# A change to a kernel

A Trainium2 kernel in raw Bass. Each change is traced through the code before it is run; then its result is given, and at the end why.

## The inputs

From the reference program:

~~~python
D_MODEL = 2048
BATCH = 1
SEQ = 512
DEPTH = 2
N_MIXERS = 4
MIX_WIDTH = D_MODEL
GROUP_WIDTH = MIX_WIDTH // N_MIXERS
HEAD_DIM = 128
N_HEADS = GROUP_WIDTH // HEAD_DIM
GLA_DK = HEAD_DIM // 2
GLA_DV = HEAD_DIM
GLA_RANK = 16
GLA_GATE_NORM = 16.0
GLA_CHUNK = 64
SWA_KV_HEADS = N_HEADS // 2
SWA_WINDOW = 128
DIFF_DQK = HEAD_DIM // 2
DIFF_BLOCK = 128
GDN_CONV = 4
GDN_CHUNK = 64
NORM_EPS = 1e-6
PROJ_SIZES = (
    N_HEADS * GLA_DK, N_HEADS * GLA_DK, N_HEADS * GLA_DV, GLA_RANK, GROUP_WIDTH,
    N_HEADS * HEAD_DIM, SWA_KV_HEADS * HEAD_DIM, SWA_KV_HEADS * HEAD_DIM, GROUP_WIDTH,
    N_HEADS * 2 * DIFF_DQK, N_HEADS * 2 * DIFF_DQK, N_HEADS * HEAD_DIM, GROUP_WIDTH,
    3 * GROUP_WIDTH, N_HEADS, N_HEADS, GROUP_WIDTH,
)
PROJ_WIDTH = 7192
kernel_name = "hybrid_parallel_heads_gla_swa_diff_gdn"
_drawn_inputs = setup_inputs
def setup_inputs(seed: int = 0) -> dict:
    key = jax.random.key(seed)
    ks = jax.random.split(key, 20)
    f32 = jnp.float32
    nrm = lambda k, shape: jax.random.normal(k, shape, f32)
    dt = jnp.exp(jax.random.uniform(ks[17], (DEPTH, N_HEADS), f32) * (math.log(0.1) - math.log(0.001)) + math.log(0.001))
    return {
        'x': nrm(ks[0], (BATCH, SEQ, D_MODEL)),
        'norm_g': 1.0 + 0.02 * nrm(ks[1], (DEPTH, D_MODEL)),
        'w_in': nrm(ks[2], (DEPTH, D_MODEL, PROJ_WIDTH)) * D_MODEL ** -0.5,
        'w_out': nrm(ks[3], (DEPTH, MIX_WIDTH, D_MODEL)) * MIX_WIDTH ** -0.5,
        'gla_w_lr2': nrm(ks[4], (DEPTH, GLA_RANK, N_HEADS * GLA_DK)) * GLA_RANK ** -0.5,
        'gla_b_lr2': 0.1 * nrm(ks[5], (DEPTH, N_HEADS * GLA_DK)),
        'gla_norm_g': 1.0 + 0.02 * nrm(ks[6], (DEPTH, GLA_DV)),
        'swa_q_norm_g': 1.0 + 0.02 * nrm(ks[7], (DEPTH, HEAD_DIM)),
        'swa_k_norm_g': 1.0 + 0.02 * nrm(ks[8], (DEPTH, HEAD_DIM)),
        'swa_sinks': nrm(ks[9], (DEPTH, N_HEADS)),
        'diff_q_norm_g': 1.0 + 0.02 * nrm(ks[10], (DEPTH, DIFF_DQK)),
        'diff_k_norm_g': 1.0 + 0.02 * nrm(ks[11], (DEPTH, DIFF_DQK)),
        'diff_lambda': 0.1 * nrm(ks[12], (DEPTH, 4, DIFF_DQK)),
        'diff_subln_g': 1.0 + 0.02 * nrm(ks[13], (DEPTH, HEAD_DIM)),
        'gdn_conv_w': nrm(ks[14], (DEPTH, GDN_CONV, 3 * GROUP_WIDTH)) * GDN_CONV ** -0.5,
        'gdn_A_log': jnp.log(jax.random.uniform(ks[15], (DEPTH, N_HEADS), f32, 1.0, 16.0)),
        'gdn_dt_bias': dt + jnp.log(-jnp.expm1(-dt)),
        'gdn_norm_g': 1.0 + 0.02 * nrm(ks[16], (DEPTH, HEAD_DIM)),
    }
def setup_inputs(seed=0):
    import zlib
    import numpy as np
    out = dict(_drawn_inputs(seed))
    spreads = {}
    factors = {'gla_b_lr2': 3.2,
     'gla_norm_g': 6.782,
     'swa_q_norm_g': 8.0,
     'swa_k_norm_g': 8.0,
     'diff_q_norm_g': 8.0,
     'diff_k_norm_g': 8.0,
     'diff_lambda': 4.35,
     'diff_subln_g': 8.0,
     'gdn_norm_g': 7.168,
     'swa_sinks': 64.0}
    for name, (base, spread) in spreads.items():
        noise = np.random.default_rng([zlib.crc32(name.encode()), seed]).standard_normal(out[name].shape)
        drawn = base * np.exp(spread * noise) if base else spread * noise
        out[name] = __import__('jax').numpy.asarray(drawn.astype(out[name].dtype))
    for name, factor in factors.items():
        out[name] = (out[name] * factor).astype(out[name].dtype)
    return out
~~~

## The kernel

This version passes the check below. Parts that the changes do not touch are left out, as marked.

~~~python
import math
from contextlib import ExitStack
import concourse.bass as bass
import numpy as np
from concourse import mybir
F32 = mybir.dt.float32
F32R = mybir.dt.float32r
U8 = mybir.dt.uint8
ALU = mybir.AluOpType
ACT = mybir.ActivationFunctionType
AX = mybir.AxisListType
P = 128
DEPTH, SEQ, D_MODEL = 2, 512, 2048
TILES = SEQ // P
KT = D_MODEL // P
GW = 512
HEADS, HD, DK = 4, 128, 64
CH = 64
# ... lines 19 to 38 left out
SLOT = dict(dq=4, dk=5, dv=8, dz=3, bz=4, az=5, aq=6, av=7, bq=11, bkv=9, cq=3, ck=11, cv=12, cz=5)
# ... lines 40 to 47 left out
PC = dict(norm=0, y=16, gq_b=32, gk_b=33, gq_c=34, gk_c=35, conv=36)
# ... lines 49 to 54 left out
class Steps:
    def __init__(self, sem, steps, before=0):
        self.sem, self.steps, self.before = sem, steps, before
        self.place = {s: i + 1 for i, s in enumerate(steps)}
        assert len(self.place) == len(steps)
        self.given = 0
    def at(self, layer, step):
        return layer * len(self.steps) + (self.before + self.place[step])
    def before_layer(self, layer):
        return layer * len(self.steps) + self.before
    def one(self, step):
        assert self.steps[self.given % len(self.steps)] == step, (self.steps[self.given % len(self.steps)], step)
        self.given += 1
        return 1
def names(fmt, *ranges):
    out = [""]
    for r in ranges:
        out = [f"{a}{'.' if a else ''}{x}" for a in out for x in r]
    return [fmt + x for x in out] if fmt else out
T = range(TILES)
H = range(HEADS)
# ... lines 76 to 96 left out
def gdn_dve():
    y = "y0 y1 y2 y3".split()
    out = ["0.kn", "1.kn"] + [f"{t}.dx{h}" for t in (0, 1) for h in H]
    for u in TWOS:
# ... lines 101 to 105 left out
        out += [f"{t}.nt{h}" for t in (a, b) for h in H] + [f"{a}.qk", f"{b}.qk", f"u{u}.up", f"u{u}.first"]
        out += [f"u{u}.{x}{i}" for i in SUBST for x in ("row", "part", "sum")]
        out += [f"u{u}.in{i}" for i in range(P // BLK)] + [f"{a}.vn", f"{a}.r"]
        out += [f"{a-1}.{x}" for x in y] if u else [f"{t}.g3" for t in T]
        out += [f"u{u}.xt", f"{b}.vn", f"u{u}.x", f"{a}.qn"]
        out += [f"u{u}.tt1", f"{b}.r", f"{b}.qn"] + ([f"{a}.{x}" for x in "rn0 rn1 rn2 rn qs".split()] if u else []) + [f"{a}.w"]
        out += ([f"{a}.s{h}" for h in range(3)] if u else []) + [f"{a}.s", f"{a}.o"]
        out += [f"{a+2}.dx{h}" for h in H] if u + 1 < len(TWOS) else []
        out += [f"{t}.{x}" for t in (a, b) for x in ("redq", "cq")]
        out += [f"{b}.{x}" for x in "rn0 rn1 rn2 rn qs".split()] + [f"{a}.redo", f"{a}.mo"] + ([f"{a+2}.kn"] if u + 1 < len(TWOS) else []) + [f"{b}.w"]
# ... lines 116 to 127 stand in the diff
        out += ([f"{t-1}.pv"] if t else []) + [f"{t}.{x}" for x in "s0 s1 pt0 pt1".split()]
    return out + [f"{TILES-1}.pv"]
def swa_act():
    return [f"{t}.{x}" for t in T for x in ("gate p0 p1 p2 p3 es" if t else "gate p0 p1 p2 p3 es PT0").split()]
def swa_dve():
    out = []
    for t in T:
        out += [f"{t}.{x}" for x in ("b0 b1 b2 b3" if t == 0 else "b0 b1 b2 b3 cm").split()]
        out += [f"{t}.{x}" for x in "mx mxs nm es g3 den rd".split()]
        out += [f"{t}.{x}" for x in ("PT1 y0 y1 y2 y3" if t == 0 else "PTp PTo y0 y1 y2 y3").split()]
# ... lines 138 to 144 left out
LONG_STAGES = {3: 20, 2: 19}
# ... lines 146 to 161 left out
def dif_dve():
    out = []
    for t in reversed(T):
        redo, y = ([f"{t+1}.redo"], [f"{t+1}.y{h}" for h in H]) if t < TILES - 1 else ([], [])
# ... lines 166 to 176 left out
def hybrid_trunk(nc, x, wstream, wsmall, pcol, prow, wlr, cf, masks, out, rows, hops):
    ctx = ExitStack()
    with ctx:
        def sb(name, shape, dt=F32):
            return ctx.enter_context(nc.sbuf_tensor(name, shape, dt))
        def sem(name):
            return ctx.enter_context(nc.semaphore(name))
# ... lines 184 to 206 left out
        eps_t = sb("eps_t", [P, 1])
        xr = sb("xr", [P, TILES, BLK])
        xr_half = sb("xr_half", [P, TILES])
        def slot(n):
            return slots[:, n - FIRST_SLOT]
# ... lines 212 to 217 left out
        def unit(n, k):
            return slot(n)[:, k].rearrange("p (h c) -> p h c", h=HEADS)
        gen = [general[:, i].rearrange("p (h c) -> p h c", h=HEADS) for i in range(2)]
        ident = cf_sb[:, 0:128]
        upto, after, upto_all, after_all = (cf_sb[:, 128 * i:128 * i + 128] for i in range(1, 5))
# ... lines 223 to 236 left out
        banks = ctx.enter_context(nc.psum_tensor("mix", [P, 4, GW], F32))
        mix = [banks[:, i] for i in range(4)]
        mh = [m.rearrange("p (h c) -> p h c", h=HEADS) for m in mix]
# ... lines 240 to 252 left out
        Y7 = slot(7)[CH:P, 2].rearrange("p (n c) -> p n c", n=8)
# ... lines 254 to 257 left out
        gs = [dict(ss=general[:, 0, 64 * i:64 * i + 8], lnk=general[:, 0, 64 * i + 8:64 * i + 12],
                   rk=general[:, 0, 64 * i + 12:64 * i + 16], irk=general[:, 0, 64 * i + 16:64 * i + 20],
                   nb=general[:, 0, 64 * i + 20:64 * i + 24], cq=general[:, 0, 64 * i + 24:64 * i + 28],
                   redo=general[:, 0, 64 * i + 28:64 * i + 32], mo=general[:, 0, 64 * i + 32:64 * i + 36])
              for i in range(2)]
# ... lines 263 to 272 stand in the diff
        W = dict(QT=slot(QT_SLOT), KT=s6[:, 0:1024].rearrange("p (g n) -> p g n", g=2), GATE=unit(6, 3),
                 SB=s7[:, 0:1024].rearrange("p (h c) -> p h c", h=HEADS),
                 PT=s7[:, 1024:2048].rearrange("p (h c) -> p h c", h=HEADS))
        turned_piece = dict(k0=smT[:, 0:256], k1=smT[:, 256:512])
        RQ = general[:, 0].rearrange("p (g c) -> p g c", c=DK)
        rsc_q = small[:, :, :].rearrange("p t c -> p (t c)")
        f10 = [slot(10)[:, i] for i in range(4)]
        Z = dict(S=((f10[0], f10[1]), (f10[2], f10[3])), WT=(unit(4, 0), unit(4, 1)), OS=unit(4, 2), SQO=unit(4, 3),
# ... lines 281 to 283 left out
                 GATE=unit(13, 0))
        rrow = slot(13)[:, 3]
        ss, rs = stat[:, 0:16], stat[:, 16:32]
        sa, sb2, sc, sd, se = (stat[:, 32 + 4 * i:36 + 4 * i] for i in range(5))
# ... lines 288 to 308 left out
        xres_in, xout = [sem(f"xres_in{n}") for n in T], sem("xout")
# ... lines 310 to 326 left out
        X_ACT = Steps(sem("x_act"), ["hi0", "hi1", "sq0", "sq1"] + [f"{s}{k}" for k in range(2, KT) for s in ("hi", "sq")])
        X_DVE = Steps(sem("x_dve"), [f"lo{k}" for k in range(6)] + ["pair0", "lo6", "g0"] + [f"lo{k}" for k in range(7, 10)] +
                      ["pair1", "four1", "g1", "lo10", "lo11"] + ["pair2"] + [f"lo{k}" for k in range(12, 16)] +
                      ["four2", "g2", "pair3", "four3", "g3"])
        S_PE = Steps(sem("setup_pe"), ["rsum", "small", "dec", "yT"])
        CZ_DVE = Steps(sem("cz_turned"), [f"t{t}" for t in range(TILES - 1, 0, -1)])
        Y_DVE = Steps(sem("y_turned"), [f"{c}{r}{f}" for c in Y_TURNED for r in range(P // BLK) for f in range(P // BLK)])
        BZ_DVE = Steps(sem("bz_turned"), [f"t{t}" for t in T])
        G_ACT = Steps(sem("swa_norm_act"), SWA_NORM_ACT)
        G_DVE = Steps(sem("swa_norm_dve"), SWA_NORM_DVE)
        S_ACT = Steps(sem("setup_act"), ["lnr", "rrow", "half", "eb", "aab", "ea", "la", "A", "L", "LT", "decs"] +
                      [f"yhi{k}" for k in range(3 * HEADS)] + ["yhiA", "yhiB"])
        S_DVE = Steps(sem("setup_dve"), ["smT", "xr", "turned", "ba", "b1", "beta", "nbeta", "av", "sp",
                                                                    "glog", "gA", "zero_tt"] +
                      [f"ylo{k}" for k in range(3 * HEADS)] + ["yloA", "yloB"])
        CONV_DVE = Steps(sem("conv_dve"), [x for c in ("dq", "dk", "dv") for b in range(5)
                                           for x in ([f"{c}{b}{s}" for s in ("t2", "t1", "t0")] if b < 4 else []) +
                                           ([f"{c}{b-1}mul"] if b else [])])
        CONV_ACT = Steps(sem("conv_act"), [x for c in ("dq", "dk", "dv")
                                           for x in [f"{c}{b}t3" for b in range(4)] + [f"{c}{b}" for b in range(4)]])
# ... lines 347 to 355 stand in the diff
        T_DVE = Steps(sem("turned_dve"), names("", T, TURNED))
        Q_ACT = Steps(sem("scaled_act"), [f"q{t}" for t in T])
        N_ACT = Steps(sem("norm_act"), names("", T, NORM_ACT))
        N_DVE = Steps(sem("norm_dve"), names("", T, NORM_DVE))
        back = list(reversed(T))
        C_PE = Steps(sem("dif_pe"), dif_pe())
        C_ACT = Steps(sem("dif_act"), dif_act())
        C_DVE = Steps(sem("dif_dve"), dif_dve())
# ... lines 364 to 397 left out
        def _(pool):
            pool.sem_inc(ws_ready, 1)
            pool.memset(zeros[:, :], 0.0).then_inc(zeros_done, 1)
            def masks():
# ... lines 402 to 405 left out
                pool.tensor_copy(m_upto, upto).then_inc(masks_done, 1)
# ... lines 407 to 445 left out
        def _(pe):
# ... lines 447 to 467 left out
            def project(l, q, kt0, kts, act_kt, turned=False, ahead=None, mixer=None, stages=1, skip=0,
                        spread=1.0, last_of=True):
                slots_n, given = int(spread * 2 * (kts - skip)), 0
                for k in range(kts):
                    if ahead:
                        ahead(k)
                    n = l * LAYER_KTS + kt0 + k
                    if n == 0:
                        first_tile()
                        continue
                    hi, lo = w_hi[:, n // 2 % HI, n % 2], w_lo[:, n % RING]
                    pe.wait_ge(w_ready, l * LAYER_KTS + (kt0 + k + 1))
                    for b in range(4):
                        if k == 0:
                            pe.wait_ge(acc_free, acc_free_value(l, q, b))
                        c = slice(b * P, b * P + P)
                        a = act_kt + k
                        if turned:
                            terms = [(hi[:, c], actT_hi[:, a]), (hi[:, c], actT_lo[:, a]), (lo[:, c], actT_hi[:, a])]
                        else:
                            terms = [(actT_hi[:, a, c], hi), (actT_hi[:, a, c], lo), (actT_lo[:, a, c], hi)]
                        for i, (lhsT, rhs) in enumerate(terms):
                            last = nc.tensor.matmul(acc[b][:, :], lhsT, rhs, start=(k == 0 and i == 0),
                                                    stop=(k == kts - 1 and i == 2))
                        if b == 3:
                            last.then_inc(kt_done, 1)
                        elif k == kts - 1:
                            last.then_inc(acc_ready, 1)
                        if mixer and b % 2 and k >= skip:
                            n = 2 * (k - skip) + b // 2 + 1
                            while given * slots_n < n * stages and given < stages:
                                next(mixer, None)
                                given += 1
                assert not mixer or given == stages
                if mixer and last_of:
                    for _ in mixer:
                        pass
# ... lines 505 to 601 left out
                    if b < TILES - 1:
                        products(b, 1, U["KE"][1], U["W"], "s")
                    products(b, 0, U["QK"][1], U["W"], "o")
                    yield
# ... lines 606 to 612 stand in the diff
                nc.tensor.matmul(mix[1][:, 0:256], smT[:, t * P:t * P + P], wlr_sb[:, :],
                                 start=True, stop=True).then_inc(A_PE.sem, A_PE.one(f"{t}.u"))
                yield
                pe.wait_ge(A_DVE.sem, A_DVE.at(l, f"{t}.gl"))
                for part in ("GH", "GL"):
                    last = nc.tensor.matmul(mix[0][:, 0:256], V["UPTO"], V[part],
                                            start=(part == "GH"), stop=(part == "GL"))
# ... lines 620 to 634 stand in the diff
                        r = slice(CH * j, CH * j + CH)
                        o = slice(DK * (h % 2), DK * (h % 2) + DK)
                        last = nc.tensor.matmul(mh[j][o, h // 2], V["KI"][r, DK * h:DK * h + DK],
# ... lines 638 to 655 stand in the diff
                def values(t):
                    n = min(t, 1) + 1
                    if t:
                        pe.wait_ge(B_DVE.sem, B_DVE.at(l, f"{t}.PTo"))
                    else:
                        pe.wait_ge(B_ACT.sem, B_ACT.at(l, f"{t}.PT0"))
                        pe.wait_ge(B_DVE.sem, B_DVE.at(l, f"{t}.PT1"))
                    for h in H:
                        for m in range(n):
                            last = nc.tensor.matmul(mh[2][:, h], W["PT"][:, h, P * m:P * m + P],
# ... lines 666 to 670 left out
                else:
                    yield
                    pe.wait_ge(A_DVE.sem, A_DVE.at(l, f"{TILES-1}.y3"))
# ... lines 674 to 677 left out
                else:
                    pe.wait_ge(B_DVE.sem, B_DVE.at(l, f"{t-1}.y3"))
# ... lines 680 to 698 left out
            def dif(l, t):
# ... lines 700 to 703 left out
                def long_scores(g):
# ... lines 705 to 708 left out
                    else:
                        pe.wait_ge(B_DVE.sem, B_DVE.at(l, f"{TILES-1}.y3"))
# ... lines 711 to 738 left out
                        last = nc.tensor.transpose(mh[2][:, h], Z["S"][h // 2][0][:, 256 * (h % 2):256 * (h % 2) + P],
                                                   ident)
# ... lines 741 to 781 left out
            def x_sums(l):
                if l == 0:
                    pe.wait_ge(consts_in, 16)
                pe.wait_ge(X_DVE.sem, X_DVE.at(l, "g3"))
                nc.tensor.matmul(mix[1][:, :], ones, sumsq, start=True, stop=True) \
                    .then_inc(S_PE.sem, S_PE.one("rsum"))
            def turn_y(l):
                pe.wait_ge(C_DVE.sem, C_DVE.at(l, "0.y3"))
# ... lines 790 to 792 left out
            for l in range(DEPTH):
# ... lines 794 to 808 left out
                def decay_ready(k, l=l):
                    if k == 8:
                        pe.wait_ge(S_DVE.sem, S_DVE.at(l, "gA"))
                        gl = glog[:, :, :].rearrange("p t h -> p (t h)")
                        for i, w in enumerate((upto_all, after_all, ones)):
                            last = nc.tensor.matmul(mix[3][:, 16 * i:16 * i + 16], w, gl, start=True, stop=True)
                        last = nc.tensor.matmul(mix[2][0:TILES * HEADS, 0:P], gl, upto_all, start=True, stop=True)
                        last.then_inc(S_PE.sem, S_PE.one("dec"))
                project(l, 2, 2 * KT, KT, 0, turned=True, ahead=decay_ready)
                delta = gdn(l)
                project(l, 3, 3 * KT, KT, 0, mixer=delta, stages=GDN_STAGES["dz"], skip=8,
                        last_of=False)
                for t in T:
# ... lines 822 to 828 stand in the diff
                            yield from swa(l, t)
                    project(l, 12 + i, (12 + i) * KT, KT, 0, mixer=both(), stages=(13, 13)[i], skip=(2, 0)[i],
                            spread=(0.95, 0.85)[i])
                for n in T:
                    def y_ready(k, n=n, l=l):
# ... lines 834 to 837 left out
                    project(l, 14 + n, IN_KTS + 12 * n, 12, 0, turned=True, ahead=y_ready, mixer=dif(l, TILES - 1 - n),
                            stages=(LONG_STAGES[3], LONG_STAGES[2], 9, 8)[n], skip=(2 if n == 0 else 0),
                            spread=(1.0, 0.8, 0.8, 0.6)[n])
# ... lines 841 to 846 left out
        def _(act):
            act.sem_inc(acc_free, 4)
            act.sem_inc(xout, 1)
            def take_out(l, c, banks=range(4)):
                q = CHUNKS.index(c)
                for b in banks:
                    wait_acc(act, l, q, b, q * KT + KT - 1)
# ... lines 854 to 856 left out
            def rms(l, St, t, ln, r, src, dst, scale, ready):
                ready()
                nc.scalar.activation(dst, src, ACT.Ln, bias=eps_t[:, :], scale=scale).then_inc(St.sem, St.one(ln))
                act.wait_ge(St.sem, St.at(l, ln))
                nc.scalar.activation(dst, dst, ACT.Exp, scale=-0.5).then_inc(St.sem, St.one(r))
# ... lines 862 to 871 left out
            def x_square(l, k):
                if k >= 8 and k % 4 == 0:
                    act.wait_ge(X_DVE.sem, X_DVE.at(l, f"g{k//4-2}"))
                nc.scalar.activation(sq[:, k % 8], xT[:, k], ACT.Square).then_inc(X_ACT.sem, X_ACT.one(f"sq{k}"))
# ... lines 876 to 879 left out
            def x_scale(l):
# ... lines 881 to 885 left out
                nc.scalar.activation(rrow, rrow, ACT.Exp, scale=-0.5).then_inc(*s("rrow"))
# ... lines 887 to 914 left out
            for l in range(DEPTH):
                act.dma_start(wlr_sb[:, :], wlr[l:l + 1].rearrange("a r n -> (a r) n")).then_inc(wlr_in, 16)
                x_scale(l)
                def conv_gate(c):
# ... lines 919 to 921 left out
                    for b in range(4):
                        act.wait_ge(acc_free, acc_free_after(l, q, b))
                        nc.scalar.activation(slot(CONV[c])[:, b], slot(SLOT[c])[:, b], ACT.Copy,
                                             scale=pcv(l, PC["conv"] + 4 * (4 * q + b) + 3)) \
# ... lines 926 to 940 left out
                    .then_inc(S_ACT.sem, S_ACT.one("eb"))
# ... lines 942 to 967 left out
                def out_scale(t):
# ... lines 969 to 972 left out
                    nc.scalar.activation(mo, mo, ACT.Exp, scale=-0.5).then_inc(D_ACT.sem, D_ACT.one(f"{t}.ro"))
                def gdn():
                    w = lambda st, step: act.wait_ge(st.sem, st.at(l, step))
                    s = lambda step: (D_ACT.sem, D_ACT.one(step))
                    def natural(t):
                        G = gs[t % 2]
                        w(D_DVE, f"{t}.kn")
                        nc.scalar.activation(U["SQ"][:, 4:8], U["KE"][t % 2], ACT.Square).then_inc(*s(f"{t}.sqk"))
                        w(D_DVE, f"{t}.dx3")
                        nc.scalar.activation(U["EX"][t % 2], U["EX"][t % 2], ACT.Exp).then_inc(*s(f"{t}.ex"))
# ... lines 983 to 986 left out
                        nc.scalar.activation(G["rk"], G["lnk"], ACT.Exp, scale=-1.0).then_inc(*s(f"{t}.rk"))
                        nc.scalar.activation(G["irk"], G["lnk"], ACT.Exp, scale=0.5).then_inc(*s(f"{t}.irk"))
                    def q_squares(t):
                        w(D_DVE, f"{t}.qn")
                        nc.scalar.activation(U["QN"][t], U["QN"][t], ACT.Square).then_inc(*s(f"{t}.sqq"))
                    for u in TWOS:
# ... lines 993 to 1009 left out
                        for i in range(GAP):
                            yield
                            if u == 0 and i < TILES:
                                if i == 0:
                                    act.wait_ge(acc_free, acc_free_after(l, CHUNKS.index("dz"), 3))
                                nc.scalar.activation(slot(SLOT["bz"])[:, i], slot(SLOT["dz"])[:, i], ACT.Tanh) \
                                    .then_inc(*s(f"{i}.gate"))
# ... lines 1017 to 1021 left out
                        nc.scalar.activation(Y7, end_pt[CH:P], ACT.Copy).then_inc(*s(f"u{u}.y7"))
                        nc.scalar.activation(two_tt[0:CH, :, 0:CH], end_fin[0:CH], ACT.Copy).then_inc(*s(f"u{u}.tt0"))
# ... lines 1024 to 1026 left out
                        nc.scalar.activation(two_tt[0:CH, :, CH:P], end_pt[0:CH], ACT.Copy).then_inc(*s(f"u{u}.tt2"))
# ... lines 1028 to 1031 left out
                        nc.scalar.activation(U["W"], U["QS"][0], ACT.Square).then_inc(*s(f"{a}.sqo"))
# ... lines 1033 to 1037 left out
                        nc.scalar.activation(U["W"], U["QS"][1], ACT.Square).then_inc(*s(f"{b}.sqo"))
                        yield
                delta = gdn()
                for c, n in GDN_STAGES.items():
                    for _ in range(n - 1):
                        next(delta)
                    if c == "bz":
                        act.wait_ge(D_DVE.sem, D_DVE.at(l, f"{TILES-1}.g3"))
                    if c == "aq":
                        act.wait_ge(D_DVE.sem, D_DVE.at(l, f"{TILES-1}.qk"))
# ... lines 1048 to 1055 left out
                def swa_inverse(c, r, width=HD):
# ... lines 1057 to 1060 left out
                    nc.scalar.activation(r, r, ACT.Exp, scale=-0.5).then_inc(G_ACT.sem, G_ACT.one(f"r{c}"))
                for t in T:
                    w = lambda st, s, t=t: act.wait_ge(st.sem, st.at(l, f"{t}.{s}"))
                    s = lambda step, t=t: (A_ACT.sem, A_ACT.one(f"{t}.{step}"))
                    w(A_PE, "u")
                    nc.scalar.activation(V["T0"], mix[1][:, 0:256], ACT.Abs).then_inc(*s("abs"))
                    w(A_ACT, "abs")
                    nc.scalar.activation(V["T0"], V["T0"], ACT.Exp, scale=-1.0).then_inc(*s("e"))
                    w(A_ACT, "e")
                    nc.scalar.activation(V["T0"], V["T0"], ACT.Ln, bias=1.0).then_inc(*s("l"))
                    w(A_PE, "cum")
                    nc.scalar.activation(V["EB"], mix[0][:, 0:256], ACT.Exp, scale=1.0 / 16).then_inc(*s("eb"))
                    nc.scalar.activation(V["ENB"], mix[0][:, 0:256], ACT.Exp, scale=-1.0 / 16).then_inc(*s("enb"))
                    gz = slot(SLOT["az"])[:, t].rearrange("p (h c) -> p h c", h=HEADS)
# ... lines 1075 to 1089 stand in the diff
                        swa_inverse("k", rsb_k)
                        act.wait_ge(G_DVE.sem, G_DVE.at(l, "tq"))
                        for h in H:
                            nc.scalar.activation(W["QT"][:, h], W["QT"][:, h], ACT.Copy, scale=pcv(l, PC["gq_b"])) \
                                .then_inc(G_ACT.sem, G_ACT.one(f"gq{h}"))
                        act.wait_ge(Y_DVE.sem, Y_DVE.at(l, f"dz{P//BLK-1}{P//BLK-1}"))
                    take_out(l, CHUNKS[8 + t])
                    if CHUNKS[8 + t] == "bq":
                        act.wait_ge(acc_free, acc_free_after(l, CHUNKS.index("bq"), 3))
                        for m in T:
# ... lines 1100 to 1109 left out
                    if CHUNKS[8 + t] == "bkv":
                        act.wait_ge(acc_free, acc_free_after(l, CHUNKS.index("bkv"), 3))
                        act.wait_ge(A_DVE.sem, A_DVE.at(l, f"{t}.ki"))
# ... lines 1113 to 1115 left out
                def y_hi(k):
                    act.wait_ge(kt_done, kt_value(l, IN_KTS - KT + k))
# ... lines 1118 to 1126 left out
                def squares(t):
# ... lines 1128 to 1130 left out
                    nc.scalar.activation(general[:, 0], slot(SLOT["ck"])[:, t], ACT.Square).then_inc(*s("ck"))
# ... lines 1132 to 1149 left out
                def scaled_q(t):
                    act.wait_ge(hop_q, 64 * (TILES * l + t + 1))
                    nc.scalar.activation(slot(SLOT["cq"])[:, t].rearrange("p (h b c) -> p h b c", h=HEADS, c=BLK),
                                         ws[:, :].rearrange("p (b h c) -> p h b c", h=HEADS, c=BLK), ACT.Copy,
                                         scale=pcv(l, PC["gq_c"])).then_inc(Q_ACT.sem, Q_ACT.one(f"q{t}"))
                act.wait_ge(acc_free, acc_free_after(l, CHUNKS.index("ck"), 3))
                act.wait_ge(A_DVE.sem, A_DVE.at(l, f"{TILES-1}.y3"))
                squares(0)
                inverses(0)
                for t in T:
                    w = lambda st, s, t=t: act.wait_ge(st.sem, st.at(l, f"{t}.{s}"))
                    s = lambda step, t=t: (B_ACT.sem, B_ACT.one(f"{t}.{step}"))
                    if t:
                        act.wait_ge(B_DVE.sem, B_DVE.at(l, f"{t-1}.g3"))
                    nc.scalar.activation(W["GATE"], slot(SLOT["bz"])[:, t].rearrange("p (h c) -> p h c", h=HEADS),
                                         ACT.Tanh).then_inc(*s("gate"))
# ... lines 1166 to 1181 left out
                    nc.scalar.activation(sd, sd, ACT.Exp).then_inc(*s("es"))
# ... lines 1183 to 1216 left out
                for t in back:
# ... lines 1218 to 1242 left out
                    if t == 0:
# ... lines 1244 to 1246 left out
                        nc.scalar.activation(actT_hi[:, 3 * HEADS:KT, P:SEQ], Z["YT"], ACT.Copy,
                                             scale=pcv(l, PC["y"] + 3 * HEADS)) \
# ... lines 1249 to 1273 left out
        def _(dve):
# ... lines 1275 to 1329 left out
            def gate(St, l, t, Zs, tmp):
# ... lines 1331 to 1352 left out
            for l in range(DEPTH):
# ... lines 1354 to 1426 left out
                dve.wait_ge(S_ACT.sem, S_ACT.at(l, "eb"))
# ... lines 1428 to 1471 left out
                def gdn_out(t):
                    gz = slot(SLOT["dz"])[:, t].rearrange("p (h c) -> p h c", h=HEADS)
# ... lines 1474 to 1530 left out
                            dve.scalar_tensor_tensor(U["S"][:, h], U["S"][:, h], decs[:, 2, t, h:h + 1], mh[1][:, h],
                                                     ALU.mult, ALU.add).then_inc(*gi(f"{t}.{('s0', 's1', 's2', 's')[h]}"))
                    else:
                        dve.tensor_copy(U["S"], mh[1]).then_inc(*gi(f"{t}.s"))
                def outputs(t):
                    gw(D_PE, f"{t}.o")
                    if t:
                        gw(D_DVE, f"{t}.qs")
                        dve.tensor_tensor(U["QS"][t % 2], mh[0], U["QS"][t % 2], ALU.add).then_inc(*gi(f"{t}.o"))
                    else:
                        dve.tensor_copy(U["QS"][0], mh[0]).then_inc(*gi(f"{t}.o"))
# ... lines 1542 to 1567 left out
                for u in TWOS:
# ... lines 1569 to 1589 left out
                    dve.tensor_copy(XT2, mh[1]).then_inc(*gi(f"u{u}.xt"))
# ... lines 1591 to 1598 left out
                    dve.tensor_copy(two_tt[CH:P, :, CH:P], end_fin[CH:P]).then_inc(*gi(f"u{u}.tt1"))
# ... lines 1600 to 1624 left out
                dve.wait_ge(D_DVE.sem, D_DVE.at(l, f"{TILES-1}.y3"))
                dve.memset(V["S"][:, 0], 0.0).then_inc(A_DVE.sem, A_DVE.one("zero_s"))
                dve.memset(V["AT"], 0.0).then_inc(A_DVE.sem, A_DVE.one("zero_a"))
                dve.tensor_copy(V["UPTO"], upto).then_inc(A_DVE.sem, A_DVE.one("upto"))
# ... lines 1629 to 1657 left out
                def dif_queries():
                    dve.wait_ge(G_ACT.sem, G_ACT.at(l, "rc"))
                    q = slot(SLOT["cq"]).rearrange("p t (g c) -> p (t g) c", c=DK)
                    dve.tensor_tensor(q, q, cols(rsc_q, n=DK), ALU.mult).then_inc(G_DVE.sem, G_DVE.one("nc"))
# ... lines 1662 to 1667 left out
                def turn_bz(t, rows):
                    dve.wait_ge(B_DVE.sem, B_DVE.at(l, f"{t}.y3"))
# ... lines 1670 to 1677 left out
                def turn_blocks(c, rows):
                    src = slot(SLOT[c]).rearrange("p t (h c) -> p t h c", h=HEADS)
                    dst = slot(Y_TURNED[c]).rearrange("p h (t c) -> p t h c", t=TILES)
                    for r in rows:
                        rs_ = slice(BLK * r, BLK * r + BLK)
                        for f in range(P // BLK):
# ... lines 1684 to 1689 stand in the diff
                    q, k = slot(SLOT["aq"])[:, t, 0:256], slot(SLOT["aq"])[:, t, 256:512]
                    w(A_ACT, "l")
                    dve.scalar_tensor_tensor(V["G"], mix[1][:, 0:256], 0.0, V["T0"], ALU.min, ALU.subtract) \
                        .then_inc(*s("g"))
                    w(A_DVE, "g")
                    dve.tensor_copy(V["GH"], V["G"]).then_inc(*s("gh"))
                    w(A_DVE, "gh")
                    dve.tensor_tensor(V["GL"], V["G"], V["GH"].bitcast(F32), ALU.subtract).then_inc(*s("gl"))
                    w(A_ACT, "enb")
                    if t == 0:
                        dve.wait_ge(acc_free, acc_free_after(l, CHUNKS.index("av"), 3))
                    dve.scalar_tensor_tensor(V["QD"], V["EB"], DK ** -0.5, q, ALU.mult, ALU.mult).then_inc(*s("qd"))
# ... lines 1702 to 1708 stand in the diff
                            dve.transpose(turned[cs, :, rows], both[rows, :, cs]).then_inc(*s(f"qk{r}{c}"))
                    grown = V["EB"].rearrange("p (q c) -> p q c", q=2)
                    for j in range(2):
                        for c in QUADS:
                            rows, cs = slice(CH * j + BLK, CH * j + CH), slice(BLK * c, BLK * c + BLK)
                            dve.transpose(V["EBT"][cs, j], grown[rows, :, cs]).then_inc(*s(f"d{j}{c}"))
                    w(A_PE, "a")
                    for i in range(2):
                        plain()
                        dve.copy_predicated(V["AT"][:, i::2], heads(m_upto)[:, 0:2], mh[3 - i][:, i::2]) \
                            .then_inc(*s(f"at{i}"))
                    w(A_PE, "us")
                    w(A_DVE, "at1")
                    for j in range(2):
                        old, new = V["S"][:, (2 * t + j) % 3], V["S"][:, (2 * t + j + 1) % 3]
                        if j:
                            w(A_DVE, "s01")
                        dve.tensor_tensor(new, mh[j][:, 0:2], old, ALU.add).then_inc(*s(f"u{j}"))
                        w(A_DVE, f"u{j}")
# ... lines 1728 to 1742 stand in the diff
                        dve.reduce_sum(rsb_q, W["QT"].rearrange("p t (h c) -> p (t h) c", h=HEADS), AX.X) \
                            .then_inc(G_DVE.sem, G_DVE.one("redq"))
                    elif t == 1:
                        swa_queries()
                    elif t == 2:
                        swa_keys()
                        dve.wait_ge(G_ACT.sem, G_ACT.at(l, f"sc{TILES-1}"))
                        dve.reduce_sum(rsc_q, slot(SLOT["bq"]).rearrange("p t (g c) -> p (t g) c", c=DK), AX.X) \
# ... lines 1751 to 1760 left out
                def sums(t):
                    s = lambda step: (N_DVE.sem, N_DVE.one(f"{t}.{step}"))
                    dve.wait_ge(N_ACT.sem, N_ACT.at(l, f"{t}.ck"))
                    dve.reduce_sum(ss[:, 0:8], RQ, AX.X).then_inc(*s("redc"))
                def normalise(t):
# ... lines 1766 to 1768 left out
                    dve.tensor_tensor(v, v, cols(rs[:, 0:8], n=DK), ALU.mult).then_inc(*s("ck"))
# ... lines 1770 to 1782 left out
                for t in T:
# ... lines 1784 to 1799 left out
                    dve.reduce_max(sa, W["SB"][:, :, 0:P], AX.X).then_inc(*s("mx"))
                    w(B_DVE, "mx")
                    dve.tensor_tensor(sa, sa, prow_all[:, l, PR["sink"]:PR["sink"] + 4], ALU.max).then_inc(*s("mxs"))
                    w(B_DVE, "mxs")
                    dve.tensor_scalar(sb2, sa, -1.0, None, ALU.mult).then_inc(*s("nm"))
# ... lines 1805 to 1808 left out
                    gz = slot(SLOT["bz"])[:, t].rearrange("p (h c) -> p h c", h=HEADS)
# ... lines 1810 to 1818 left out
                    if t:
                        turned = banks[:, 0:2].rearrange("p b (h c) -> p (b h) c", h=2)[:, :, 0:P]
                        dve.tensor_tensor(W["PT"][:, :, 0:P], turned, heads(after_all), ALU.mult).then_inc(*s("PTp"))
                        dve.tensor_tensor(W["PT"][:, :, P:2 * P], turned, heads(upto_all), ALU.mult).then_inc(*s("PTo"))
# ... lines 1823 to 1837 left out
                def turn_cz(t):
                    dve.wait_ge(C_DVE.sem, C_DVE.at(l, f"{t}.y3"))
# ... lines 1840 to 1863 left out
                    dve.reduce_sum(ss[:, 0:4], Z["SQO"], AX.X).then_inc(C_DVE.sem, C_DVE.one(f"{t}.redo"))
                def dif_out(t):
                    gz = slot(SLOT["cz"])[:, t].rearrange("p (h c) -> p h c", h=HEADS)
# ... lines 1867 to 1871 left out
                for t in back:
# ... lines 1873 to 1880 left out
                                dve.scalar_tensor_tensor(Z["S"][g][m][:, 256 * i:256 * i + n],
                                                         dist[:, 384 - P * t:384 - P * t + n], -SLOPES_C[h],
                                                         mix[2 * g + m][:, 256 * i:256 * i + n], ALU.mult, ALU.add) \
# ... lines 1884 to 1898 left out
                            dve.scalar_tensor_tensor(Z["S"][g][0][:, c], Z["S"][g][1][:, c], stat[:, 24 + h:25 + h],
                                                     Z["S"][g][0][:, c], ALU.mult, ALU.add).then_inc(*s(f"w{h}"))
# ... lines 1901 to 1926 left out
                    def long_weights(h):
                        S = [a[:, h, 0:n] for a in Z["LONG_S"]]
# ... lines 1929 to 1938 left out
                    for h in H if t >= TWO_HEADS else ():
                        S = [a[:, h] for a in Z["LONG_S"]]
# ... lines 1941 to 1956 left out
                    gz = slot(SLOT["cz"])[:, t].rearrange("p (h c) -> p h c", h=HEADS)
# ... lines 1958 to 2056 left out
~~~

## The check

Each version is built for the chip and then run in the instruction-level simulator with its race detector on. The run must end, and the outputs must be finite and agree with the reference within bounds. A version can fail by a data race, a semaphore race, a deadlock, NaN or inf, wrong values, a read of memory that it has not written, or a refusal by the build. The simulator fills memory that was never written with NaN and refuses most reads of bytes that still belong to an earlier tile.

## Change 1, to the kernel above

~~~diff
--- before.py
+++ after.py
@@ -116,12 +116,26 @@
         out += [f"{a}.{x}" for x in y] + ([f"{b}.s{x}" for x in ("0", "1", "2", "")] if b < TILES - 1 else [])
         out += [f"{b}.o"] + ([f"{b+2}.dx{h}" for h in H] + [f"{b+2}.kn"] if u + 1 < len(TWOS) else [])
     return out + [f"{TILES-1}.{x}" for x in ["redo", "mo"] + y]
-GLA_PE = "u cum a us o".split()
-GLA_ACT = "abs e l eb enb gate sqo0 sqo1 lno ro".split()
 QUADS = range(P // BLK)
-GLA_DVE = ("g gh gl qd ki".split() + [f"qk{r}{c}" for r in QUADS for c in QUADS] +
-           [f"d{j}{c}" for j in range(2) for c in QUADS] +
-           "at0 at1 u0 s00 s01 u1 s10 s11 g3 redo y0 y1 y2 y3".split())
+def gla_pe():
+    out = []
+    for t in T:
+        out += [f"{t}.u", f"{t}.cum"] + ([f"{t-1}.o"] if t else []) + [f"{t}.a", f"{t}.us"]
+    return out + [f"{TILES-1}.o"]
+def gla_act():
+    out = []
+    for t in T:
+        out += [f"{t}.{x}" for x in "abs e l eb enb gate".split()]
+        out += [f"{m}.{x}" for m in ([t - 1] if t else []) + ([t] if t == TILES - 1 else []) for x in "sqo0 sqo1 lno ro".split()]
+    return out
+def gla_dve():
+    out = []
+    for t in T:
+        out += [f"{t}.{x}" for x in "g gh gl qd ki".split() + [f"qk{r}{c}" for r in QUADS for c in QUADS]]
+        out += [f"{t}.d{j}{c}" for j in range(2) for c in QUADS] + [f"{t}.at0", f"{t}.at1"]
+        out += [f"{t}.{x}" for x in "u0 s00 s01 u1 s10 s11".split()] + ([f"{t-1}.redo"] + [f"{t-1}.y{h}" for h in H] if t else [])
+        out += [f"{t}.g3"]
+    return out + [f"{TILES-1}.{x}" for x in "redo y0 y1 y2 y3".split()]
 def swa_pe():
     out = []
     for t in T:
@@ -263,10 +277,10 @@
         s12 = slot(12).rearrange("p a b -> p (a b)")
         s13 = slot(13).rearrange("p a b -> p (a b)")
         V = dict(T0=s12[:, 128:384], G=s12[:, 384:640], EB=s12[:, 640:896],
-                 ENB=s12[:, 896:1152], EBT=s12[:, 0:128].rearrange("p (j q c) -> p j q c", j=2, q=2),
+                 ENB=s13[:, 512:768], EBT=s12[:, 0:128].rearrange("p (j q c) -> p j q c", j=2, q=2),
                  QD=s13[:, 0:256], KI=s13[:, 256:512],
                  GH=halves[:, 0:256], GL=halves[:, 256:512], UPTO=halves[:, 512:640],
-                 QKT=s12[:, 1536:2048], GATE=unit(13, 3), SQO=gen[1], AT=gen[0],
+                 QKT=(s12[:, 1536:2048], s12[:, 1024:1536]), GATE=unit(13, 3), SQO=gen[1], AT=gen[0],
                  S=s13[:, 768:1536].rearrange("p (s p2 c) -> p s p2 c", s=3, p2=2))
         s6 = slot(6).rearrange("p a b -> p (a b)")
         s7 = slot(7).rearrange("p a b -> p (a b)")
@@ -347,9 +361,9 @@
         D_PE = Steps(sem("gdn_pe"), gdn_pe())
         D_ACT = Steps(sem("gdn_act"), gdn_act())
         D_DVE = Steps(sem("gdn_dve"), gdn_dve())
-        A_PE = Steps(sem("gla_pe"), names("", T, GLA_PE))
-        A_ACT = Steps(sem("gla_act"), names("", T, GLA_ACT))
-        A_DVE = Steps(sem("gla_dve"), ["zero_s", "zero_a", "upto"] + names("", T, GLA_DVE))
+        A_PE = Steps(sem("gla_pe"), gla_pe())
+        A_ACT = Steps(sem("gla_act"), gla_act())
+        A_DVE = Steps(sem("gla_dve"), ["zero_s", "zero_a", "upto"] + gla_dve())
         B_PE = Steps(sem("swa_pe"), swa_pe())
         B_ACT = Steps(sem("swa_act"), swa_act())
         B_DVE = Steps(sem("swa_dve"), swa_dve())
@@ -606,7 +620,7 @@
             def gla(l, t):
                 yield
                 if t:
-                    pe.wait_ge(A_DVE.sem, A_DVE.at(l, f"{t-1}.y3"))
+                    pe.wait_ge(A_DVE.sem, A_DVE.at(l, f"{t-1}.u1"))
                 else:
                     pe.wait_ge(D_DVE.sem, D_DVE.at(l, f"{TILES-1}.y3"))
                 pe.wait_ge(wlr_in, l * 16 + 16)
@@ -620,15 +634,26 @@
                 last.then_inc(A_PE.sem, A_PE.one(f"{t}.cum"))
                 yield
                 yield
+                def from_state(t):
+                    pe.wait_ge(A_DVE.sem, A_DVE.at(l, f"{t}.s11"))
+                    for h in H:
+                        b, p = slice(DK * (h % 2), DK * (h % 2) + DK), h // 2
+                        for j in range(2):
+                            r = slice(CH * j, CH * j + CH)
+                            last = nc.tensor.matmul(mh[3 - h % 2][r, h ^ 1], V["QKT"][t % 2][b, P * p + CH * j:P * p + CH * j + CH],
+                                                    V["S"][b, (2 * t + j) % 3, p], start=False, stop=h > 1)
+                    last.then_inc(A_PE.sem, A_PE.one(f"{t}.o"))
                 pe.wait_ge(A_DVE.sem, A_DVE.at(l, f"{t}.qk33"))
                 plain()
+                if t:
+                    from_state(t - 1)
                 for p in range(2):
                     for j in range(2):
                         for i in range(2):
                             r, c = slice(CH * j, CH * j + CH), slice(P * p + CH * j, P * p + CH * j + CH)
                             b, h = slice(DK * i, DK * i + DK), 2 * p + i
-                            last = nc.tensor.matmul(mh[3 - i][r, h, r], V["QKT"][b, 256 + c.start:256 + c.stop],
-                                                    V["QKT"][b, c], start=True, stop=True)
+                            last = nc.tensor.matmul(mh[3 - i][r, h, r], V["QKT"][t % 2][b, 256 + c.start:256 + c.stop],
+                                                    V["QKT"][t % 2][b, c], start=True, stop=True)
                 last.then_inc(A_PE.sem, A_PE.one(f"{t}.a"))
                 for h in H:
                     for j in range(2):
@@ -638,18 +663,15 @@
                                                 slot(SLOT["av"])[r, t, HD * h:HD * h + HD], start=True, stop=True)
                 last.then_inc(A_PE.sem, A_PE.one(f"{t}.us"))
                 yield
-                pe.wait_ge(A_DVE.sem, A_DVE.at(l, f"{t}.s11"))
+                yield
+                pe.wait_ge(A_DVE.sem, A_DVE.at(l, f"{t}.at1"))
+                if t:
+                    pe.wait_ge(A_DVE.sem, A_DVE.at(l, f"{t-1}.y3"))
                 for h in H:
-                    nc.tensor.matmul(mh[3 if h % 2 else 1][:, h], V["AT"][:, h],
+                    nc.tensor.matmul(mh[3 - h % 2][:, h ^ 1], V["AT"][:, h],
                                      slot(SLOT["av"])[:, t, HD * h:HD * h + HD], start=h < 2, stop=False)
-                for h in H:
-                    b, p = slice(DK * (h % 2), DK * (h % 2) + DK), h // 2
-                    o = mh[3 if h % 2 else 1]
-                    for j in range(2):
-                        r = slice(CH * j, CH * j + CH)
-                        last = nc.tensor.matmul(o[r, h], V["QKT"][b, P * p + CH * j:P * p + CH * j + CH],
-                                                V["S"][b, (2 * t + j) % 3, p], start=False, stop=h > 1)
-                last.then_inc(A_PE.sem, A_PE.one(f"{t}.o"))
+                if t == TILES - 1:
+                    from_state(t)
                 yield
             def swa(l, t):
                 kv = slot(SLOT["bkv"])
@@ -822,7 +844,7 @@
                     project(l, 4 + t, (4 + t) * KT, KT, 0, mixer=delta, stages=GDN_STAGES[CHUNKS[4 + t]],
                             last_of=t == TILES - 1)
                 for t in T:
-                    project(l, 8 + t, (8 + t) * KT, KT, 0, mixer=gla(l, t), stages=6, skip=1, spread=0.75)
+                    project(l, 8 + t, (8 + t) * KT, KT, 0, mixer=gla(l, t), stages=7, skip=1, spread=0.87)
                 for i in range(2):
                     def both(l=l, i=i):
                         for t in (2 * i, 2 * i + 1):
@@ -1075,15 +1097,19 @@
                     nc.scalar.activation(V["GATE"], gz, ACT.Tanh).then_inc(*s("gate"))
                     if t == TILES - 1:
                         swa_inverse("c", rsc_q, DK)
-                    w(A_PE, "o")
-                    for i in range(2):
-                        nc.scalar.activation(V["SQO"][:, i::2], mh[1 + 2 * i][:, i::2], ACT.Square) \
-                            .then_inc(*s(f"sqo{i}"))
-                    w(A_DVE, "redo")
-                    nc.scalar.activation(sa, ss[:, 0:4], ACT.Ln, bias=eps_t[:, :], scale=1.0 / HD) \
-                        .then_inc(*s("lno"))
-                    w(A_ACT, "lno")
-                    nc.scalar.activation(sa, sa, ACT.Exp, scale=-0.5).then_inc(*s("ro"))
+                    for m in ([t - 1] if t else []) + ([t] if t == TILES - 1 else []):
+                        if m < t:
+                            act.wait_ge(A_DVE.sem, A_DVE.at(l, f"{t}.at1"))
+                        else:
+                            act.wait_ge(A_PE.sem, A_PE.at(l, f"{m}.o"))
+                        for i in range(2):
+                            nc.scalar.activation(V["SQO"][:, i::2], mh[3 - i][:, 1 - i::2], ACT.Square) \
+                                .then_inc(A_ACT.sem, A_ACT.one(f"{m}.sqo{i}"))
+                        act.wait_ge(A_DVE.sem, A_DVE.at(l, f"{m}.redo"))
+                        nc.scalar.activation(sa, ss[:, 0:4], ACT.Ln, bias=eps_t[:, :], scale=1.0 / HD) \
+                            .then_inc(A_ACT.sem, A_ACT.one(f"{m}.lno"))
+                        act.wait_ge(A_ACT.sem, A_ACT.at(l, f"{m}.lno"))
+                        nc.scalar.activation(sa, sa, ACT.Exp, scale=-0.5).then_inc(A_ACT.sem, A_ACT.one(f"{m}.ro"))
                     if CHUNKS[8 + t] == "bkv":
                         swa_inverse("q", rsb_q)
                     if CHUNKS[8 + t] == "cq":
@@ -1684,6 +1710,16 @@
                             fs = slice(BLK * f, BLK * f + BLK)
                             dve.transpose(dst[fs, :, :, rs_], src[rs_, :, :, fs]) \
                                 .then_inc(Y_DVE.sem, Y_DVE.one(f"{c}{r}{f}"))
+                def output_sums(t):
+                    dve.wait_ge(A_ACT.sem, A_ACT.at(l, f"{t}.sqo1"))
+                    dve.reduce_sum(ss[:, 0:4], V["SQO"], AX.X).then_inc(A_DVE.sem, A_DVE.one(f"{t}.redo"))
+                def outputs(t):
+                    gz = slot(SLOT["az"])[:, t].rearrange("p (h c) -> p h c", h=HEADS)
+                    dve.wait_ge(A_ACT.sem, A_ACT.at(l, f"{t}.ro"))
+                    dve.wait_ge(A_DVE.sem, A_DVE.at(l, f"{t}.g3"))
+                    for h in H:
+                        dve.scalar_tensor_tensor(gz[:, h], mh[3 - h % 2][:, h ^ 1], sa[:, h:h + 1], gz[:, h],
+                                                 ALU.mult, ALU.mult).then_inc(A_DVE.sem, A_DVE.one(f"{t}.y{h}"))
                 for t in T:
                     w = lambda st, s, t=t: dve.wait_ge(st.sem, st.at(l, f"{t}.{s}"))
                     s = lambda step, t=t: (A_DVE.sem, A_DVE.one(f"{t}.{step}"))
@@ -1702,7 +1738,7 @@
                     dve.tensor_tensor(V["KI"], V["ENB"], k, ALU.mult).then_inc(*s("ki"))
                     w(A_DVE, "ki")
                     both = s13[:, 0:512].rearrange("p (n c) -> p n c", n=4)
-                    turned = V["QKT"].rearrange("p (n c) -> p n c", n=4)
+                    turned = V["QKT"][t % 2].rearrange("p (n c) -> p n c", n=4)
                     for r in QUADS:
                         for c in QUADS:
                             rows, cs = slice(BLK * r, BLK * r + BLK), slice(BLK * c, BLK * c + BLK)
@@ -1728,15 +1764,14 @@
                         for p in range(2):
                             dve.tensor_scalar(new[:, p], new[:, p], V["EBT"][:, j, p, BLK - 1:BLK], None,
                                               ALU.mult).then_inc(*s(f"s{j}{p}"))
+                    if t:
+                        output_sums(t - 1)
+                        outputs(t - 1)
                     gz = slot(SLOT["az"])[:, t].rearrange("p (h c) -> p h c", h=HEADS)
                     gate(A_DVE, l, t, gz, V["GATE"])
-                    w(A_ACT, "sqo1")
-                    dve.reduce_sum(ss[:, 0:4], V["SQO"], AX.X).then_inc(*s("redo"))
-                    w(A_ACT, "ro")
-                    w(A_DVE, "g3")
-                    for h in H:
-                        dve.scalar_tensor_tensor(gz[:, h], mh[3 if h % 2 else 1][:, h], sa[:, h:h + 1], gz[:, h],
-                                                 ALU.mult, ALU.mult).then_inc(*s(f"y{h}"))
+                    if t == TILES - 1:
+                        output_sums(t)
+                        outputs(t)
                     if t == 0:
                         turn_blocks("dz", range(P // BLK))
                         dve.wait_ge(G_ACT.sem, G_ACT.at(l, f"sq{TILES-1}"))
~~~

### Trace

1. The hunks in order.
- Step lists: PE `t-1.o` moves between `t.cum` and `t.a`; ACT `sqo..ro` and DVE `redo`, `y0..y3` of tile t-1 move into trip t.
- `V`: `ENB` moves to `s13[:, 512:768]`; `QKT` becomes a pair, `s12[:, 1536:2048]` and `s12[:, 1024:1536]`.
- `A_PE`, `A_ACT`, `A_DVE` take the new lists.
- PE `gla`: the opening wait goes from `t-1.y3` to `t-1.u1`.
- `from_state(t-1)` is issued before the `a` matmuls; its outputs go to `mh[3 - h % 2][r, h ^ 1]`.
- The AT·V matmuls move to `mh[3 - h % 2][:, h ^ 1]` behind `t.at1` and `t-1.y3`; one more `yield`.
- `stages=7`, `spread=0.87`.
- ACT squares read `mh[3 - i][:, 1 - i::2]` behind `t.at1` or `m.o`.
- DVE gains `output_sums`, `outputs`, uses `QKT[t % 2]`, and calls them one trip late.

2. Do the lists match issue order? PE issues u, cum, `t-1.o`, a, us, and `3.o` last. ACT issues abs..gate, then m = t-1, then m = 3 at t = 3. DVE issues s11, `t-1.redo`, `t-1.y*`, `t.g3`, then `3.redo`. All three agree with the lists. Yields: the first, one after u, two after cum, two after us, one final: 7. `slots_n = int(0.87*2*15) = 26` and n reaches 30, so `given == stages` holds.

3. Placement. s13 holds QD 0:256, KI 256:512, ENB 512:768, S 768:1536, GATE 1536:2048. s12 holds EBT 0:128, T0, G, EB up to 896, then QKT[1] 1024:1536 and QKT[0] 1536:2048. No overlap, no growth. ENB is written by `t.enb` before `w(A_ACT, "enb")`; QKT[1] is written by `1.qk*` before PE's wait on `qk33`. The GDN users of these bytes are left out; PE's first trip waits for D_DVE `3.y3`.

4. PSUM columns. A bank has four slots of 128 columns. Scores `a` go to `mh[3 - i][r, 2p+i]`: bank 3 slots 0, 2, bank 2 slots 1, 3. Outputs go to h0: bank 3 slot 1, h1: bank 2 slot 0, h2: bank 3 slot 3, h3: bank 2 slot 2. The two sets are disjoint. ACT maps `SQO[:, 0::2]` from `mh[3][:, 1::2]` (heads 0, 2) and `SQO[:, 1::2]` from `mh[2][:, 0::2]` (heads 1, 3), correctly.

5. Written-bits. In trip t the AT·V matmul of h0 starts bank 3 and h1 starts bank 2; h2, h3 find clear bits and overwrite. Does a start reach banks 2 or 3 before `from_state(t)`? Between them `t+1.u` starts `mix[1]` and `t+1.cum` starts `mix[0]` only; `project` writes `acc`. `from_state(t)` with `start=False` therefore adds, and precedes the `a` starts, which the Trainium skill, PSUM — Partial Sum Buffer, says clear bits and keep data. The values survive for the later reads.

6. Row tiles. That same page warns against different row tiles writing one bank. In `from_state` and in `a`, rows 0:64 (even h, i = 0) write bank 3 and rows 64:128 write bank 2, so the split holds in both loops.

7. Engines on banks 2 and 3, t = 1. PE writes `0.o`, `1.a`; DVE `at0/at1` read after `w(A_PE, "a")`. ACT `0.sqo` waits for `1.at1`, which follows `1.a` and so `0.o`, since matmuls complete in order. DVE `0.y*` wait for `0.ro`. PE's AT·V of tile 1 waits for `1.at1` and `0.y3`. Next trip `1.o` and `2.a` follow on PE. At t = 3, ACT `3.sqo` waits `3.o`, which follows `2.y3`. No two engines share a bank unordered.

8. The loosened opening wait. `t.u` overwrites `mix[1]` and `t.cum` overwrites `mix[0]`; their last DVE readers are `t-1.u1` and `t-1.u0`, and u1 is issued after `w(A_DVE, "s01")`. ACT's reads of `mix[0]` precede through `w(A_ACT, "enb")`. Closed for PSUM.

9. What else hung on `t-1.y3`? ACT in trip t writes EB after `t.cum`, which follows DVE `t.gl`. DVE `t.g` waits ACT `t.l`, behind PE `t.u`, behind `t-1.u1`. EB's readers `t-1.qd`, `d*` precede `w(A_DVE, "at1")` of trip t-1. Covered.

10. GATE. ACT `t.gate` overwrites `V["GATE"]`, which DVE `gate` of tile t-1 read up to `t-1.g3`. Previously `t-1.y3` covered it through PE. Now for t = 1: ACT sees `1.cum`, behind DVE `1.gl`. `1.gl` waits `1.gh`, a value of `A_DVE.sem` beyond `0.g3`; the DVE queue is FIFO and the count includes `0.g3`. So `0.g3` is complete before `1.gate`. The body of `gate` is left out.

11. EBT. `t.d*` overwrite EBT read by `t-1.s1*`; DVE waits on its own `t.g`, a later count. Closed.

12. State slots. `from_state(t-1)` reads slots (2t-2)%3 and (2t-1)%3; for t = 1 these are 0 and 1. DVE trip 1 writes slot 0 at u0 and slot 1 at u1, after `w(A_PE, "us")`, which is beyond `0.o`. For t = 3 the same: reads 1, 2, writes 1, 2 after `3.us`. `from_state(3)` reads slots 0, 1 after `3.s11`; u1 writes slot 2. Correct states are read.

13. QKT. `t.qk*` write `QKT[t % 2]`, last read by `t-2.o`, which DVE passed at `w(A_PE, "a")` of trip t-1. Closed.

14. AT. DVE `t.at*` overwrite AT, read by the AT·V matmuls of tile t-1. Those carry no increment, but precede `t.a` on PE in completion order, and DVE waits `t.a`. KI, read by `t-1.us`, is rewritten after DVE waited for it.

15. SQO, `ss`, `sa`. ACT `m.sqo` rewrites SQO read by `m-1.redo`, on which ACT itself waited. `m.redo` rewrites `ss`, read by `m-1.lno`, passed through `m-1.ro`. `m.lno` rewrites `sa` after `m.redo`; `m-1.y*` have lower counts. For m = 3, `3.redo` follows `2.y3` in count. Closed.

16. Deadlock? ACT trip t waits DVE `t.at1`, which needs PE `t.a`, a stage of chunk 8+t; that chunk's banks need `take_out` of chunk 7+t, issued at the end of ACT trip t-1. PE's wait on `t-1.y3` needs ACT `t-1.ro`, issued in trip t before `take_out`. At t = 0 ACT reaches `take_out` without waiting for o. At t = 3 `swa_inverse("c")` needs DVE's t = 2 tail and precedes the squares; that tail needs ACT trip 2 only. The bodies of `swa_queries`, `swa_keys` and lines 1100 to 1109 and 1113 to 1115 are left out. No cycle appears in the printed lines.

17. SWA squares. At t = 0 and t = 2 ACT's squares after `take_out` now run without `t.redo` having passed; the printed guard is `act.wait_ge(A_DVE.sem, ... f"{t}.ki")`. Their destinations are left out. The reductions read `W["QT"]` and slot `bq`, not gla buffers.

18. Weighing. No fault follows from the printed lines. The riskiest new access is `from_state(t-1)` accumulating a trip late onto banks 2 and 3; it is closed by its place before the `a` starts and by `pe.wait_ge(... f"{t-1}.y3")` ahead of the next AT·V. Residual risk lies in the omitted SWA normalisation lines against the moved `ENB` and delayed outputs, which would show as a race. The version is expected to pass.

Verdict before the run: it passes the check (chance of passing: 66 in 100).

### Result

The version passed the check.

## Why change 1 passed

A near version failed with a data race:

~~~text
PsumBankConflict: PSUM bank conflict (core 0): Activation READ(mix) and the earlier PE WRITE(mix) both use PSUM bank 7, partitions 0-31, and nothing orders them: the earlier instruction is PE instruction #2131 and engine Activation is only synchronized with PE instructions through #2126.
Prior Instruction I-5343 :  PE Matmult out=[dt.float32@mix_set+1792:[[2048, 64], [1, 64]]] in=[dt.float32@slots_set+19584:[[22528, 64], [1, 64]], dt.float32@slots_set+19840:[[22528, 64], [1, 64]]] start_tensor_calc=True stop_tensor_calc=True tile_size=(64, 64) tile_position=(0, 0) 
[cut]
~~~

From that version to this one:

~~~diff
--- before.py
+++ after.py
@@ -133,6 +133,6 @@
     for t in T:
         out += [f"{t}.{x}" for x in "g gh gl qd ki".split() + [f"qk{r}{c}" for r in QUADS for c in QUADS]]
-        out += [f"{t}.d{j}{c}" for j in range(2) for c in QUADS] + [f"{t}.at0", f"{t}.at1"] + ([f"{t-1}.redo"] if t else [])
-        out += [f"{t}.{x}" for x in "u0 s00 s01 u1 s10 s11".split()] + ([f"{t-1}.y{h}" for h in H] if t else [])
+        out += [f"{t}.d{j}{c}" for j in range(2) for c in QUADS] + [f"{t}.at0", f"{t}.at1"]
+        out += [f"{t}.{x}" for x in "u0 s00 s01 u1 s10 s11".split()] + ([f"{t-1}.redo"] + [f"{t-1}.y{h}" for h in H] if t else [])
         out += [f"{t}.g3"]
     return out + [f"{TILES-1}.{x}" for x in "redo y0 y1 y2 y3".split()]
@@ -1099,5 +1099,8 @@
                         swa_inverse("c", rsc_q, DK)
                     for m in ([t - 1] if t else []) + ([t] if t == TILES - 1 else []):
-                        act.wait_ge(A_PE.sem, A_PE.at(l, f"{m}.o"))
+                        if m < t:
+                            act.wait_ge(A_DVE.sem, A_DVE.at(l, f"{t}.at1"))
+                        else:
+                            act.wait_ge(A_PE.sem, A_PE.at(l, f"{m}.o"))
                         for i in range(2):
                             nc.scalar.activation(V["SQO"][:, i::2], mh[3 - i][:, 1 - i::2], ACT.Square) \
@@ -1753,6 +1756,4 @@
                     w(A_PE, "us")
                     w(A_DVE, "at1")
-                    if t:
-                        output_sums(t - 1)
                     for j in range(2):
                         old, new = V["S"][:, (2 * t + j) % 3], V["S"][:, (2 * t + j + 1) % 3]
@@ -1765,4 +1766,5 @@
                                               ALU.mult).then_inc(*s(f"s{j}{p}"))
                     if t:
+                        output_sums(t - 1)
                         outputs(t - 1)
                     gz = slot(SLOT["az"])[:, t].rearrange("p (h c) -> p h c", h=HEADS)
~~~

The weak spot is banks `mix[2]` and `mix[3]`, which hold tile t-1's outputs while PE writes tile t's scores into their other columns. The Trainium skill, PSUM — Partial Sum Buffer, gives the rule: two engines on one bank and quadrant collide even on disjoint columns. The message agrees with it.

In the near version ScalarE's squares waited only on `act.wait_ge(A_PE.sem, A_PE.at(l, f"{m}.o"))`, and PE issues the `a` matmuls right after that step. I-5343 writes `mix_set+1792`, a 64 by 64 tile with a start flag: 1792 is three banks of 512 plus 256, so `mh[3 - i][r, h, r]` with p = 1, j = 0, i = 0. It is the fifth `a` matmul, which fits #2131 if #2126 is the `o` step, as is likely. The read is likely `sqo0`, on `mh[3]`.

This version uses `act.wait_ge(A_DVE.sem, A_DVE.at(l, f"{t}.at1"))` for `m < t`. `at1` follows `w(A_PE, "a")`, so the squares come after all eight score matmuls and after VectorE's own reads of both banks. PE's next write there waits for `{t-1}.y3`. For the last tile no scores follow, so `o` suffices. Behaviour on a chip: not run.

The trace in hindsight. Step 7 decided it: "ACT `0.sqo` waits for `1.at1`, which follows `1.a`" is the wait that the near version lacked. Only step 17 is found partly false, and the verdict did not rest on it. Step 18 ranked the late `from_state` accumulation as the riskiest access; the near run points to the squares' read instead. Steps 3, 10 and 16 rested on left-out lines. Step 17 names trips that `CHUNKS`, which is not printed, would fix, and the `ki` wait it cites is printed only in the `"bkv"` branch, which runs in one trip and so cannot guard the squares of both trips that it names. The pass settles, for the simulator, the doubts about the moved `ENB`, the SWA normalisation lines and a deadlock.

To carry over. When a PSUM read is delayed into the next trip and that trip's matmuls write other columns of the same bank, check that, for each access by any other engine to that bank and quadrant, the reader waits for it or it waits for the reader, not only that the reader waits for the matmul that produced its data.
